# A change to a kernel

A Trainium2 kernel in raw Bass for eight cores. Each change is traced through the code before it is run; then its result is given, and at the end why.

## The inputs

From the reference program:

~~~python
D_MODEL = 2048
BATCH = 8
SEQ = 2048
DEPTH = 1
M_HEADS = 4
M_DH = 256
M_W = M_HEADS * M_DH
CONV_K = 4
CHUNK = 64
A_HEADS = 8
A_NOPE = 128
A_ROPE = 64
A_DV = 128
A_DQK = A_NOPE + A_ROPE
A_W = A_HEADS * A_DV
Q_LORA = 512
KV_LORA = 512
ROPE_THETA = 10000.0
Q_BLOCK = 128
N_MEM = 256
C_HEADS = 4
C_DH = 256
C_W = C_HEADS * C_DH
N_BRANCH = 3
EPS = 1e-6
IN_SPLITS = (2 * M_W, M_W, M_W, M_W, M_HEADS, M_HEADS,
             Q_LORA, KV_LORA, A_ROPE, A_W,
             C_W, C_W,
             N_BRANCH * D_MODEL)
IN_DIM = sum(IN_SPLITS)
kernel_name = "hybrid_mlstm_mla_memory_gated"
def setup_inputs(seed: int = 0) -> dict:
    key = jax.random.key(seed)
    ks = jax.random.split(key, 24)
    f32 = jnp.float32
    def nrm(k, shape, fan_in):
        return jax.random.normal(k, shape, f32) * (fan_in ** -0.5)
    def gain(k, shape):
        return 1.0 + 0.02 * jax.random.normal(k, shape, f32)
    x = jax.random.normal(ks[0], (BATCH, SEQ, D_MODEL), f32)
    mem = jax.random.normal(ks[1], (BATCH, N_MEM, D_MODEL), f32)
    start = jax.random.randint(ks[2], (BATCH, 1), 0, 4096, dtype=jnp.int32)
    positions = start + jnp.arange(SEQ, dtype=jnp.int32)[None, :]
    return {
        "x": x,
        "mem": mem,
        "positions": positions,
        "w_in": nrm(ks[3], (DEPTH, D_MODEL, IN_DIM), D_MODEL),
        "b_igate": 0.1 * jax.random.normal(ks[4], (DEPTH, M_HEADS), f32),
        "b_fgate": 3.0 + 3.0 * jax.random.uniform(ks[5], (DEPTH, M_HEADS), f32),
        "conv_w": nrm(ks[6], (DEPTH, CONV_K, 2 * M_W), CONV_K),
        "conv_b": 0.02 * jax.random.normal(ks[7], (DEPTH, 2 * M_W), f32),
        "mh_norm": gain(ks[8], (DEPTH, M_W)),
        "cq_norm": gain(ks[9], (DEPTH, Q_LORA)),
        "w_uq": nrm(ks[10], (DEPTH, Q_LORA, A_HEADS * A_DQK), Q_LORA),
        "ckv_norm": gain(ks[11], (DEPTH, KV_LORA)),
        "w_ukv": nrm(ks[12], (DEPTH, KV_LORA, A_HEADS * (A_NOPE + A_DV)), KV_LORA),
        "mem_norm": gain(ks[13], (DEPTH, D_MODEL)),
        "w_mem_kv": nrm(ks[14], (DEPTH, D_MODEL, 2 * C_W), D_MODEL),
        "w_br_m": nrm(ks[15], (DEPTH, M_W, D_MODEL), M_W),
        "w_br_a": nrm(ks[16], (DEPTH, A_W, D_MODEL), A_W),
        "w_br_c": nrm(ks[17], (DEPTH, C_W, D_MODEL), C_W),
        "w_out": nrm(ks[18], (DEPTH, D_MODEL, D_MODEL), D_MODEL),
        "norm": gain(ks[19], (DEPTH, D_MODEL)),
        "final_norm": gain(ks[20], (D_MODEL,)),
    }
~~~

## The kernel

This version passes the check below. Parts that the changes do not touch are left out, as marked.

~~~python
import math
import contextlib
import itertools
import numpy as np
import concourse.bass as bass
import concourse.mybir as mybir
from concourse.bass_utils import run_bass_kernel_spmd
F32 = mybir.dt.float32
BF16 = mybir.dt.bfloat16
I32 = mybir.dt.int32
AF = mybir.ActivationFunctionType
ALU = mybir.AluOpType
S = 2048
# ... lines 14 to 23 left out
MM = 0.2133
# ... lines 25 to 35 left out
class FW:
# ... lines 37 to 65 left out
    def wait_res(self, e, res):
# ... lines 67 to 101 left out
    def op(self, e, fn, reads=(), writes=(), accs=()):
        self._deps(e, reads, writes, accs)
        ins = fn(self.eng[e])
        self.cnt[e] += 1
        ins.then_inc(self.sem[e], 1)
        self._mark(e, e, self.cnt[e], reads, writes, accs)
    def dma(self, q, out, in_, reads=(), writes=(), accs=()):
        self._deps(q, reads, writes, accs)
        d = self.dq[q]
        i = d["i"]
        d["i"] = (i + 1) % len(d["sems"])
        key = (q, i)
        if d["vals"][i]:
            self.wait(q, key, d["vals"][i])
        ins = self.eng[q].dma_start(out=out, in_=in_)
        d["vals"][i] += 16
        ins.then_inc(d["sems"][i], 16)
        self._mark(q, key, d["vals"][i], reads, writes, accs)
# ... lines 120 to 129 left out
        self.mem, self.h, self.a, self.b = mem, h, a, b
# ... lines 131 to 134 left out
class Mem:
    def __init__(self, nc, lo, hi):
        self.nc, self.free, self.tomb, self.n = nc, [(lo, hi)], [], 0
    def alloc(self, name, shape, dt, n=1, top=False):
        sz = int(np.prod(shape[1:])) * (2 if dt == BF16 else 4)
        sz = (sz + 31) // 32 * 32
        fit = [i for i, (a, b) in enumerate(self.free) if b - a >= sz]
        assert fit, ("no room for", name, sz, self.free)
        i = fit[-1] if top else fit[0]
        a, b = self.free.pop(i)
        if top:
            t0 = b - sz
            rest = [(a, t0)]
        else:
            t0 = a
            rest = [(a + sz, b)]
        self.free[i:i] = [x for x in rest if x[1] > x[0]]
        inh = {}
        for (ta, tb, ev) in self.tomb:
            if ta < t0 + sz and t0 < tb:
                for k, v in ev.items():
                    inh[k] = max(inh.get(k, 0), v)
        self.n += 1
        h = self.nc.alloc_sbuf_tensor_at("%s_%d" % (name, self.n), list(shape), dt, offset=t0)
        return Tile(self, h, t0, t0 + sz, n, inh)
    def release(self, *tiles):
        for t in tiles:
            ev = {}
            for r in t.rs:
                for dd in (r.w, r.r):
                    for k, v in dd.items():
                        ev[k] = max(ev.get(k, 0), v)
            self.tomb = [x for x in self.tomb if not (t.a <= x[0] and x[1] <= t.b)]
            self.tomb.append((t.a, t.b, ev))
            self.free.append((t.a, t.b))
        self.free.sort()
        out = []
        for a, b in self.free:
            if out and out[-1][1] == a:
                out[-1] = (out[-1][0], b)
            else:
                out.append((a, b))
        self.free = out
class Ring:
    def __init__(self, items):
        self.items, self.i = list(items), 0
    def next(self):
        x = self.items[self.i % len(self.items)]
        self.i += 1
        return x
def build():
# ... lines 186 to 219 left out
    KRT_d = dscr("KRT", [128, S])
# ... lines 221 to 224 left out
    QRT_d = dscr("QRT", [512, S])
# ... lines 226 to 233 left out
    def dr(*key):
        if key not in dres:
            dres[key] = Res()
        return dres[key]
    with contextlib.ExitStack() as es:
        fw = FW(nc, es)
        mem = Mem(nc, 16512, 229344)
        banks = [(es.enter_context(nc.psum_tensor("bk%d" % i, [128, 512], F32)), Bank()) for i in range(8)]
        DB = Ring(banks[0:4])
        SB = banks[2:8]
        def b16(bk, k):
            return bk[:].bitcast(BF16).rearrange("p (k n) -> p k n", k=k)
        def mm(bk, r_bk, o, lhsT, rhs, start, stop, reads):
            fw.op("pe", lambda e: e.matmul(bk[o] if not isinstance(o, bass.AP) else o, lhsT=lhsT, rhs=rhs, start=start, stop=stop),
                  reads=reads, writes=[r_bk])
        def act(out, in_, func, reads, writes, accs=(), **kw):
            fw.op("act", lambda e: e.activation(out=out, in_=in_, func=func, **kw), reads=reads, writes=writes, accs=accs)
        def copy(eng, out, in_, reads, writes, accs=()):
            if eng == "act":
                fw.op("act", lambda e: e.copy(out=out, in_=in_), reads=reads, writes=writes, accs=accs)
            else:
                fw.op(eng, lambda e: e.tensor_copy(out=out, in_=in_), reads=reads, writes=writes, accs=accs)
        def tt(eng, out, in0, in1, op, reads, writes, accs=()):
            fw.op(eng, lambda e: e.tensor_tensor(out=out, in0=in0, in1=in1, op=op), reads=reads, writes=writes, accs=accs)
        def ts(eng, out, in0, s1, s2, op0, op1, reads, writes, accs=()):
            fw.op(eng, lambda e: e.tensor_scalar(out=out, in0=in0, scalar1=s1, scalar2=s2, op0=op0, op1=op1) if op1 is not None else
                  e.tensor_scalar(out=out, in0=in0, scalar1=s1, scalar2=None, op0=op0), reads=reads, writes=writes, accs=accs)
        def stt(out, in0, sc, in1, op0, op1, reads, writes, accs=()):
# ... lines 262 to 275 left out
        def evac_copy(out, in_, reads, writes, accs=()):
            alt[0] += 1
            copy("act" if alt[0] % 2 else "dve", out, in_, reads, writes, accs)
        def tiles(name, cnt, shape, dt, **kw):
            return [mem.alloc("%s%d" % (name, i), shape, dt, **kw) for i in range(cnt)]
        marks = set()
        RC = Res()
        identb = mem.alloc("identb", [128, 128], BF16)
        identf = mem.alloc("identf", [128, 128], F32)
        mneg = mem.alloc("mneg", [128, 128], BF16)
# ... lines 286 to 378 left out
        P = {}
        def p0_gen():
# ... lines 381 to 399 left out
            def step(x=None, c=None):
# ... lines 401 to 407 left out
                if c:
                    which, t_, bk, r_bk = c
# ... lines 410 to 542 left out
        def trig_gen():
# ... lines 544 to 579 left out
            for k, t in enumerate((a_, c_, m_)):
                fw.dma("sp", TRG_d[k], t[:], reads=[t.r], writes=[dr("TRG", k)])
            mem.release(cst, post, a_, c_, m_, ang, rr)
        def trig_spread():
            cosT = P["cos"] = mem.alloc("cosT", [128, S], F32, n=4)
            sinT = P["sin"] = mem.alloc("sinT", [128, S], F32, n=4)
            for dst, ks in ((cosT, COSK), (sinT, SINK)):
                for j in range(4):
                    fw.dma("sp", dst[32 * j:32 * j + 32, :].rearrange("p (g q) -> p g q", g=4), TRG_d[ks[j]].rearrange("(g f) q -> f g q", g=4),
                           reads=[dr("TRG", ks[j])], accs=dst.rs)
        def p1_gen():
            DB.items = banks[:]
            cqnT, ckvnT = P["cqnT"], P["ckvnT"]
            ob = Ring(tiles("ob", 6, [128, S], BF16, n=2))
# ... lines 594 to 597 left out
            def rotate(o, tb, bk, r_bk):
                cols = slice(tb * 512, (tb + 1) * 512)
                t1, t2 = t1s.next(), t1s.next()
                tt("dve", t1[:], bk[:, 0:512], cosT[:, cols], ALU.mult, [r_bk, cosT.rs[tb]], [t1.r])
                tt("dve", t2[0:64, :], bk[64:128, 0:512], sinT[64:128, cols], ALU.mult, [r_bk, sinT.rs[tb]], [t2.r])
                tt("dve", t2[64:128, :], bk[0:64, 0:512], sinT[0:64, cols], ALU.mult, [r_bk, sinT.rs[tb]], [], [t2.r])
                tt("pool", o[:, cols], t1[:], t2[:], ALU.add, [t1.r, t2.r], *half(o, tb))
# ... lines 605 to 609 left out
            for hh in range(8):
# ... lines 611 to 618 left out
                if hh == 1:
                    P["p0_end"]()
                    P["sing"] = True
                    for _ in P["tg"]:
# ... lines 623 to 625 left out
                    t1s = Ring(tiles("ro", 4, [128, 512], F32))
                fw.dma("sp", KNT_d[hh * 128:(hh + 1) * 128, :], o[:], reads=o.rs, accs=[dr("KNT", hh)])
            w_done("uk")
            w = w_get("uv")
            for tp in range(NT // 2):
                o = ob.next()
                for u in range(4):
                    t_ = 2 * tp + u // 2
                    yield from tm_unit(w.sub(4 * (u % 2), 4), 512, lambda kc: ckvnT[:, kc, t_ * 128:(t_ + 1) * 128], [ckvnT.rs[t_ // 4]],
                                       lambda bk, r_bk: part_v(o, u, bk, r_bk), q=4)
                fw.dma("sp", VA_d[:, :, 2 * tp:2 * tp + 2, :].rearrange("h p t c -> p h (t c)"), o[:].rearrange("p (h t) -> p h t", h=8), reads=o.rs, accs=[dr("VA")])
            w_done("uv")
            mem.release(ckvnT)
            w = w_get("kr")
            kro = ob.next()
            for tb in range(4):
# ... lines 642 to 648 stand in the diff
                o3 = [ob.next() for _ in range(3)]
                for tb in range(4):
                    cols = slice(tb * 512, (tb + 1) * 512)
                    for ci in ((2, 0, 1) if pr or tb else (0, 1, 2)):
                        o = o3[ci]
                        def ev(bk, r_bk):
                            if ci == 2:
                                rotate(o, tb, bk, r_bk)
                            else:
                                copy("act", o[:, cols], bk[:, 0:512], [r_bk], *half(o, tb))
                        yield from fm_unit(wb, ci * 128, 128, lambda kc: cqnT[:, kc, cols], [cqnT.rs[tb]], ev, q=4)
                    if tb % 2:
                        c = slice(tb * 512 - 512, tb * 512 + 512)
                        for ci in range(2):
# ... lines 663 to 670 stand in the diff
            P["kmT"] = mem.alloc("kmT", [128, 8, 256], BF16)
            P["vm"] = mem.alloc("vm", [128, 2, 4, 260], BF16)
            fw.op("dve", lambda e: e.memset(P["vm"][:, :, :, 256:257], 2.0), writes=[P["vm"].r])
            P["e16"] = Ring(tiles("e16_", 6, [128, 516], BF16))
            P["e32"] = Ring(tiles("e32_", 2, [128, 512], F32))
# ... lines 676 to 683 left out
            DB.items = banks[0:2]
            marks.add("MLA")
        def gmh_load(h):
            fw.dma("sp", P["gmh"][h % 2][:], gmh_d[:, h * 256:(h + 1) * 256], writes=[P["gmh"][h % 2].r])
        def silu2_evac(bk, r_bk, dst_d, dkey):
            th, o = P["e32"].next(), P["e16"].next()
            act(th[:], bk[:, 0:512], AF.Tanh, [r_bk], [th.r], scale=0.5)
# ... lines 691 to 695 left out
        def gate_block(name, dst_d, dname, blk):
            w = w_get(name)
            for ci in range(4):
# ... lines 699 to 701 left out
                for tb in range(4):
                    yield from fm_unit(w, ci * 128, 128, lambda kc: hcol(kc, tb), rhg(tb),
                                       lambda bk, r_bk: silu2_evac(bk, r_bk, dst_d[row:row + 128, tb * 512:(tb + 1) * 512], dr(dname, blk * 4 + ci, tb)))
                marks.add("%s%d" % (dname, blk * 4 + ci))
            w_done(name)
        def me_block(j):
# ... lines 708 to 713 left out
            else:
                for t_ in range(2):
                    yield from tm_unit(w, 512, lambda kc: memnT[:, kc, t_ * 128:(t_ + 1) * 128], [memnT.r],
                                       lambda bk, r_bk: evac_copy(P["vm"][:, t_, 2 * (j - 2):2 * (j - 2) + 2, 0:256], bk[:, 0:512].rearrange("p (h c) -> p h c", h=2), [r_bk], [], [P["vm"].r]))
            w_done("me%d" % j)
            if j == 3:
                mem.release(memnT)
        def qk_block(h):
            if h == 0:
                P["pre"] = Ring(tiles("pre", 3, [128, 516], F32))
                P["y"] = Ring(tiles("y", 3, [128, 512], F32))
# ... lines 725 to 728 left out
            for ci in range(4):
# ... lines 730 to 733 left out
                nxt = P["pre"].next()
                fw.op("dve", lambda e: e.memset(nxt[:, 0:3], 0.0), writes=[nxt.r])
                for tb in range(4):
                    def ev(bk, r_bk):
                        p, y, o = nxt, P["y"].next(), P["e16"].next()
                        copy("act", p[:, 3:515], bk[:, 0:512], [r_bk], [], accs=[p.r])
                        act(y[:], bk[:, 0:512], AF.Identity, [r_bk, cw.r, cb.r], [y.r], scale=cw[:, j, 3:4], bias=cb[:, j:j + 1])
                        if tb < 3:
                            nx2 = P["pre"].next()
                            copy("act", nx2[:, 0:3], bk[:, 509:512], [r_bk], [nx2.r])
# ... lines 744 to 747 left out
                        def late(dst=dst, nm=nm, jj=jj, tb=tb):
                            act(p[:, 0:512], y[:], AF.Tanh, [y.r], [p.r], scale=0.5)
                            stt(o[:, 0:512], p[:, 0:512], 1.0, y[:], ALU.add, ALU.mult, [p.r, y.r], [o.r])
                            fw.dma("sp", dst[2 * tb:2 * tb + 2, :, jj, :].rearrange("c p t -> p c t"), o[:, 0:512].rearrange("p (c t) -> p c t", c=2), reads=[o.r], accs=[dr(nm, tb)])
# ... lines 752 to 754 left out
                    for v in fm_unit(w, ci * 128, 128, lambda kc: hcol(kc, tb), rhg(tb), lambda bk, r_bk: box.append(ev(bk, r_bk))):
                        yield 0.7 * v
                    nxt = box[0]
# ... lines 758 to 760 left out
            if h == 3:
                mem.release(P["cw"], P["cb"], *P["pre"].items, *P["y"].items)
        def v_block(jv):
            bif = P["bif"]
            w = w_get("v%d" % jv)
            for t_ in range(NT):
                if t_ == 8:
# ... lines 768 to 771 left out
                for u in range(2):
                    h = 2 * jv + u
                    def ev(bk, r_bk):
                        evac_copy(ov[:, u, 0:256], bk[:, 0:256], [r_bk], [], [o.r])
                        tt("dve", GIF[:, h:8:4, t_], bk[:, 256:258], bif[:, h:8:4], ALU.add, [r_bk, bif.r], [], accs=[r_gif])
                    yield from tm_unit(w, 258, lambda kc: htile(kc, t_), [rh[t_]], ev, c0=258 * u)
# ... lines 778 to 783 stand in the diff
            w = w_get("oz%d" % h)
            for t_ in range(NT):
                if t_ == 8:
                    yield from inner("oz%d" % h)
                def ev(bk, r_bk):
                    th, o = P["e32"].next(), P["e16"].next()
                    act(th[:], bk[:, 0:512], AF.Tanh, [r_bk], [th.r], scale=0.5)
                    stt(th[:, 256:512], th[:, 256:512], 1.0, bk[:, 256:512], ALU.add, ALU.mult, [th.r, r_bk], [th.r])
                    stt(th[:, 0:256], th[:, 0:256], 1.0, th[:, 256:512], ALU.add, ALU.mult, [th.r], [th.r])
                    tt("pool", o[:, 0:256], th[:, 0:256], gmh[:], ALU.mult, [th.r, gmh.r], [o.r])
                    fw.dma("sp", MG_d[t_ * 128:(t_ + 1) * 128, h * 256:(h + 1) * 256], o[:, 0:256], reads=[o.r], accs=[dr("MG", t_ // 2)])
# ... lines 795 to 801 stand in the diff
                gmh_load(h + 2)
            if h == 3:
                mem.release(*P["gmh"])
        def cq_block(blk):
            w = w_get("cq%d" % blk)
            for ci in range(4):
                row = (blk * 4 + ci) * 128
                for tb in range(4):
                    def ev(bk, r_bk):
                        o = P["e16"].next()
                        evac_copy(o[:, 0:512], bk[:, 0:512], [r_bk], [o.r])
                        fw.dma("sp", CQT_d[row:row + 128, tb * 512:(tb + 1) * 512], o[:, 0:512], reads=[o.r], accs=[dr("CQT", blk * 4 + ci, tb)])
                    yield from fm_unit(w, ci * 128, 128, lambda kc: hcol(kc, tb), rhg(tb), ev)
            w_done("cq%d" % blk)
        def cz_block(blk):
            w = w_get("cz%d" % blk)
            for t_ in range(NT):
                yield from tm_unit(w, 512, lambda kc: htile(kc, t_), [rh[t_]],
                                   lambda bk, r_bk: silu2_evac(bk, r_bk, CZ_d[t_ * 128:(t_ + 1) * 128, blk * 512:(blk + 1) * 512], dr("CZ", t_ // 4)))
                if blk == 1 and t_ % 4 == 3:
                    marks.add("CZ%d" % (t_ // 4))
            wst["last"] = w.t
            w_done("cz%d" % blk)
        def mid_gen():
            for nm in [x for x in MIX + LAST if x[:2] != "me"]:
                if nm == LAST[-1]:
                    mem.release(ws[1 - wloaded[nm].slot])
# ... lines 829 to 834 left out
                elif k == "cz":
                    yield from cz_block(j)
                elif k == "cq":
                    yield from cq_block(j)
                else:
# ... lines 840 to 878 stand in the diff
            def tick():
                for x in list(todo):
                    x[0] -= 1
                    if x[0] <= 0:
# ... lines 883 to 889 stand in the diff
                def f1():
                    copy("dve", hi[:], acc[:], [acc.r], [hi.r])
# ... lines 892 to 900 stand in the diff
                    o = has.next()
                    tt("dve", o[:], u[:], rb[:], ALU.mult, [u.r, rb.r], [o.r])
                    fw.dma("sp", HAT_d[qb // 2, :, h, (qb % 2) * 512:(qb % 2) * 512 + 512], o[:], reads=[o.r], accs=[dr("HAT", qb // 2)])
                later(1, f1)
                later(4, f2)
                later(5, f3)
# ... lines 907 to 949 stand in the diff
                        loads_az(h + 1)
            while todo:
                tick()
# ... lines 953 to 961 stand in the diff
            Bt, Gt, tmpg = [T(n, [128, 64], F32) for n in ("Bt", "Gt", "tmpg")]
            btT = T("btT", [64, 128], F32)
            misc = bub = bob = Ring(SB)
            GIv = GIF[:, 0:4, :].rearrange("p h t -> p (h t)")
            GFv = GIF[:, 4:8, :].rearrange("p h t -> p (h t)")
            ts("dve", Mneg[:], maskf[:], -1.0, 30000.0, ALU.add, ALU.mult, [maskf.r], [Mneg.r])
            act(tmpg[:], GFv, AF.Exp, [r_gif], [tmpg.r], scale=-1.0)
# ... lines 969 to 971 left out
            mm(bk, r_bk, (slice(None), slice(0, 64)), maskf[:], tmpg[:], True, True, [tmpg.r, maskf.r])
            ts("dve", Bt[:], bk[:, 0:64], -1.0, None, ALU.mult, None, [r_bk], [Bt.r])
            bk2, r_bk2 = misc.next()
            mm(bk2, r_bk2, (slice(None), slice(0, 64)), onesf[:], tmpg[:], True, True, [tmpg.r, RM])
# ... lines 976 to 978 left out
            tt("dve", tmpg[:], Gt[:], At[:], ALU.add, [Gt.r, At.r], [tmpg.r])
            act(WS[:], tmpg[:], AF.Exp, [tmpg.r], [WS.r])
            bk3, r_bk3 = misc.next()
            fw.op("pe", lambda e: e.transpose(out=bk3[0:64, 0:128], in_=Bt[:], identity=identf[:]), reads=[Bt.r, RC], writes=[r_bk3])
            copy("act", btT[:], bk3[0:64, 0:128], [r_bk3], [btT.r])
# ... lines 984 to 989 stand in the diff
            hrs = tiles("hr", 2, [128, 4, 258], F32, top=True)
            hts = tiles("hmt", 2, [128, 1024], BF16, top=True)
            q2s = tiles("mq", 2, [128, 8, 256], BF16, top=True)
            k2s = tiles("mk", 2, [128, 8, 256], BF16, top=True)
            v2s = tiles("mv", 3, [128, 4, 258], BF16, top=True)
# ... lines 995 to 1000 left out
            stm = Ring(tiles("stm", 2, [128, 16], F32, top=True))
            PTs = tiles("PT", 2, [128, 4, 128], BF16)
            def loads(cp):
                i = cp % 2
                fw.dma("sp", q2s[i][:], MQT_d[cp], reads=[dr("MQT", cp // 2)], writes=[q2s[i].r])
                fw.dma("sp", k2s[i][:], MKT_d[cp], reads=[dr("MKT", cp // 2)], writes=[k2s[i].r])
            def loads_v(c):
                if c < 16:
                    fw.dma("sp", v2s[c % 3][:].rearrange("p a b -> p (a b)"), MV_d[c * 128:(c + 1) * 128, :], reads=[dr("MV", c // 2)], writes=[v2s[c % 3].r])
            def loads_g(c):
                if c < 16:
                    fw.dma("sp", g2s[c % 2][:], MG_d[c * 128:(c + 1) * 128, :], reads=[dr("MG", c // 2)], writes=[g2s[c % 2].r])
            def loads_b(c):
                if c < 16:
                    fw.dma("sp", B2s[c % 3][:].rearrange("p a b -> p (a b)"), BH_d[c:c + 1].rearrange("o a b -> o (a b)").partition_broadcast(128), reads=[dr("BH")], writes=[B2s[c % 3].r])
            def P1d(c):
                B2, DT = B2s[c % 3], DTs[c % 2]
                Av = At[:].rearrange("p (h t) -> p h t", h=4)[:, :, c:c + 1].to_broadcast([128, 4, 128])
                tt("pool", DT[:], B2[:], Mneg[:].unsqueeze(1).to_broadcast([128, 4, 128]), ALU.add, [B2.r, Mneg.r], [DT.r])
                tt("pool", DT[:], DT[:], Av, ALU.add, [DT.r, At.r], [DT.r])
            def P1e(c):
                i, o = (c // 2) % 2, slice((c % 2) * 128, (c % 2) * 128 + 128)
                q2, B2, EB, DT, qe = q2s[i], B2s[c % 3], EBs[c % 3], DTs[c % 2], qes[c % 3]
                act(EB[:], B2[:], AF.Exp, [B2.r], [EB.r])
                act(DT[:], DT[:], AF.Exp, [DT.r], [DT.r])
                if c > 0:
                    for k in range(2):
                        tt("pool", qe[:, :, k, :], q2[:, :, o].rearrange("p (h k) t -> p h k t", k=2)[:, :, k, :], EB[:], ALU.mult, [q2.r, EB.r], [qe.r])
                loads_b(c + 3)
            def P1s(c):
                i, o = (c // 2) % 2, slice((c % 2) * 128, (c % 2) * 128 + 128)
                q2, k2, DT, PT = q2s[i], k2s[i], DTs[c % 2], PTs[c % 2]
                bs, r_bs = misc.next()
                for h in range(4):
                    for k in range(2):
                        mm(bs, r_bs, (slice(None), slice(h * 128, (h + 1) * 128)), k2[:, 2 * h + k, o], q2[:, 2 * h + k, o], k == 0, k == 1, [k2.r, q2.r])
                tt("dve", PT[:], bs[:].rearrange("p (h t) -> p h t", h=4), DT[:], ALU.mult, [r_bs, DT.r], [PT.r])
            def P1k(c):
# ... lines 1039 to 1042 left out
                for k in range(8):
                    fw.op("pe", lambda e: e.transpose(out=btb[:, k, :], in_=k2[:, k, o], identity=identb[:]), reads=[k2.r, RC], writes=[r_bt])
                WSv = WS[:].rearrange("p (h t) -> p h t", h=4)[:, :, c:c + 1].to_broadcast([128, 4, 256])
                tt("dve", kw[:], bt[:].bitcast(BF16).rearrange("p (h d) -> p h d", h=4), WSv, ALU.mult, [r_bt, WS.r], [kw.r])
# ... lines 1047 to 1146 left out
        def c_gen():
# ... lines 1148 to 1156 left out
            def loads(si):
                h, qb = steps[si]
# ... lines 1159 to 1164 left out
            def scores(si):
                h, qb = steps[si]
# ... lines 1167 to 1195 left out
            Ps = Ring(tiles("Pc", 4, [128, 512], BF16, top=True))
            yield 1.0
            nxt = scores(0)
            yield 1.0
            turns = []
            for si, (h, qb) in enumerate(steps):
# ... lines 1202 to 1204 left out
                if si + 1 < 16:
                    nxt = scores(si + 1)
# ... lines 1207 to 1221 left out
                if h == 3:
                    turns += range(4 * qb, 4 * qb + 4)
                if h == 2:
                    if qb < 3:
                        yield ("need", "CZ%d" % (qb + 1))
                    loads_z(4 * qb + 4)
                    loads_z(4 * qb + 5)
                if h == 3:
                    loads_z(4 * qb + 6)
                    loads_z(4 * qb + 7)
            yield 1.5
            while turns:
                turn(turns.pop(0))
                yield 1.2
            marks.add("HC1")
            mem.release(kmT, vm, *cqs, *czs.items, *Ps.items, *rds.items, *hcs, *hos.items)
        def d_gen():
            mem.release(wst["last"], *P["e16"].items, *P["e32"].items)
# ... lines 1240 to 1253 left out
            def bload():
                u = ld["b"]
                if u >= len(units):
                    return
                ld["b"] += 1
                th, c, b = units[u]
                t = wb[u % 4]
                fw.dma("pool", t[:].rearrange("p a b -> p (a b)"), wGB_d[c, b, :, 16:24, :].rearrange("p a b -> p (a b)"), writes=[t.r])
            def hload(th, b):
                nm, src = (("HMT", HMT_d), ("HAT", HAT_d), ("HCT", HCT_d))[b]
                o = hb[b][:].rearrange("p a b c -> p (a b c)" if b != 1 else "p a b -> p (a b)")
                i = src[th].rearrange("p a b -> p (a b)")
                for j in range(4):
                    c = slice(j * 2048, (j + 1) * 2048)
                    hq.append(lambda c=c, j=j: fw.dma("act", o[:, c], i[:, c], reads=[dr(nm, th)], writes=[hb[b].r] if j == 0 else [], accs=[hb[b].r] if j else []))
            hq = []
            def gate_unit(u, ring):
# ... lines 1271 to 1273 left out
                for tb in range(2):
                    bk, r_bk = DB.next()
                    for kc in range(16):
                        mm(bk, r_bk, (slice(None), slice(None)), w[:, kc, :], hcol(kc, 2 * th + tb), kc == 0, kc == 15, [w.r] + rhg(2 * th + tb))
                        if kc % 8 == 7:
                            yield 8 * MM
                    sg = ring.next()
                    act(sg[:], bk[:], AF.Tanh, [r_bk], [sg.r], scale=0.5)
                    gates[u].append(sg)
# ... lines 1283 to 1290 stand in the diff
            hload(0, 1)
            for u in range(LA):
                for i, v in enumerate(gate_unit(u, sring)):
# ... lines 1294 to 1299 stand in the diff
            acc = tiles("acc", 2, [128, 512], F32)
            merged = [mem.alloc("mer0", [128, 16, 1024], BF16), None]
            wo, gfin = [None] * 4, None
            def wo_load(n4, t):
                wo[n4] = t
                fw.dma("pool", t[:].rearrange("p a b -> p (a b)"), wOUT_d[n4].rearrange("p a b -> p (a b)"), writes=[t.r])
            for u, (th, c, b) in enumerate(units):
                if (th, c, b) == (1, 0, 0):
                    for r in rh[0:8]:
                        for dd in (r.w, r.r):
                            for k, v in dd.items():
                                hTs[0].r.r[k] = max(v, hTs[0].r.r.get(k, 0))
                    mem.release(hTs[0])
# ... lines 1313 to 1315 left out
                if u == LA:
                    sg4 = tiles("sh", 4, [128, 512], F32)
                    mem.release(*sgs)
                    sgs = sg4
                    wo0 = mem.alloc("wo0", [128, 16, 512], BF16)
                    sring = Ring(sgs)
# ... lines 1322 to 1324 left out
                sg2 = gates.pop(u)
                for tb in range(2):
                    cols = slice(tb * 512, (tb + 1) * 512)
                    bk, r_bk = DB.next()
                    for kc in range(8):
                        mm(bk, r_bk, (slice(None), slice(None)), w[:, kc, :], (hb[0][:, 2 * tb:2 * tb + 2, kc, :] if b == 0 else hb[1][:, kc, cols] if b == 1 else hb[2][:, 4 * tb:4 * tb + 4, kc, :]), kc == 0, kc == 7, [w.r, hb[b].r])
                    sg, a = sg2[tb], acc[tb]
                    if b == 0:
                        stt(a[:], sg[:], 1.0, bk[:], ALU.add, ALU.mult, [sg.r, r_bk], [a.r])
                    else:
                        t = tmps.next()
                        stt(t[:], sg[:], 1.0, bk[:], ALU.add, ALU.mult, [sg.r, r_bk], [t.r])
                        if b == 1:
                            tt("pool", a[:], a[:], t[:], ALU.add, [a.r, t.r], [a.r])
                        else:
                            tt("pool", merged[th][:, c, cols], a[:], t[:], ALU.add, [a.r, t.r], [], accs=[merged[th].r])
                    yield 8 * MM
                bload()
                if th == 0 and c == 15:
                    hload(1, b)
                    while hq:
                        hq.pop(0)()
                if th == 1 and c == 15 and b < 2:
                    mem.release(hb[b])
                    wo_load(1 + b, mem.alloc("wo%d" % (1 + b), [128, 16, 512], BF16))
            for r in rh[8:16]:
                for dd in (r.w, r.r):
                    for k, v in dd.items():
                        hTs[1].r.r[k] = max(v, hTs[1].r.r.get(k, 0))
            mem.release(hTs[1])
            wo3 = mem.alloc("wo3", [128, 16, 512], BF16)
            mem.release(hb[2], *wg, *wb, *sgs, *tmps.items, *acc)
            gfin = mem.alloc("gfin", [128, D], F32)
            xts = Ring(tiles("xo", 6, [128, D], F32, n=4))
# ... lines 1359 to 1374 left out
            def ofin(t):
                xt = cur.pop(t)
                r_s = sto.rs[t]
                c = t * 8
                act(jo[:], xt[:], AF.Square, xt.rs, [jo.r, r_s], scale=1.0 / math.sqrt(D), accum_out=sto[:, c:c + 1])
# ... lines 1380 to 1383 left out
            def osq(t, n4):
                xt, c = cur[t], t * 8
                n = slice(n4 * 512, (n4 + 1) * 512)
                act(jo[:, n], xt[:, n], AF.Square, [xt.rs[n4]], [jo.r, sto.rs[t]], scale=1.0 / math.sqrt(D), accum_out=sto[:, c + n4:c + n4 + 1])
            def olast(t):
# ... lines 1389 to 1391 left out
                for n4 in range(4):
# ... lines 1393 to 1395 left out
                    tt("dve", yt[:, n], xt[:, n], gfin[:, n], ALU.mult, [xt.rs[n4], gfin.r], [yt.rs[n4]])
                    if n4 == 1:
                        tt("dve", sto[:, c + 4:c + 5], sto[:, c:c + 1], sto[:, c + 1:c + 2], ALU.add, [r_s], [r_s])
                    if n4 == 2:
                        stt(sto[:, c + 4:c + 5], sto[:, c + 4:c + 5], EPS, sto[:, c + 2:c + 3], ALU.add, ALU.add, [r_s], [r_s])
                    yield 16 * MM
                act(sto[:, c + 5:c + 6], sto[:, c + 3:c + 4], AF.Ln, [r_s], [r_s], bias=sto[:, c + 4:c + 5])
                act(sto[:, c + 5:c + 6], sto[:, c + 5:c + 6], AF.Exp, [r_s], [r_s], scale=-0.5)
                for n4 in range(4):
# ... lines 1405 to 1407 left out
                    else:
                        act(yt[:, n], yt[:, n], AF.Copy, [yt.rs[n4], r_s], [yt.rs[n4]], scale=sto[:, c + 5:c + 6])
# ... lines 1410 to 1417 left out
            for n4 in range(4):
                for t in range(4):
                    ounit(t, n4)
                    yield 16 * MM
            for t in range(4):
                ofin(t)
            for t in range(4, NT - 1):
                for n4 in range(4):
                    ounit(t, n4)
                    yield 16 * MM
                ofin(t)
            yield from olast(NT - 1)
        def dense_all():
            yield from p0_gen()
# ... lines 1432 to 1438 stand in the diff
                if st["gen"] is None:
                    if st["i"] >= len(sides) or sides[st["i"]][1] not in marks:
                        return False
                    st["gen"], st["ratio"] = sides[st["i"]][0](), sides[st["i"]][2]
                    st["i"] += 1
                    st["d"] = st["s"] = 0.0
                if st["need"] is not None:
                    if st["need"] not in marks:
                        return False
                    st["need"] = None
# ... lines 1449 to 1453 left out
                if isinstance(v, tuple):
                    st["need"] = v[1]
# ... lines 1456 to 1458 left out
        for v in dense_all():
            if isinstance(v, tuple):
                while v[1] not in marks:
                    assert side_step() or v[1] in marks, v
# ... lines 1463 to 1476 left out
def prep_shared(inp):
# ... lines 1478 to 1481 left out
    for h in range(4):
        blocks.append(np.concatenate([O_QK + h * 256 + ar(256), O_QK + 1024 + h * 256 + ar(256)]))
    for h in range(4):
        blocks.append(np.concatenate([O_O + h * 256 + ar(256), O_Z + h * 256 + ar(256)]))
# ... lines 1486 to 1494 left out
    for pr in range(4):
        a, b = 2 * pr * 192, (2 * pr + 1) * 192
        cols = [a + ar(128), b + ar(128), a + 128 + x1, b + 128 + x1, a + 128 + x2, b + 128 + x2]
        uq.append(_tile_w(w_uq[:, np.concatenate(cols)]))
# ... lines 1499 to 1540 left out
def kernel(**inputs):
# ... lines 1542 to 1548 left out
    res = run_bass_kernel_spmd(nc, in_maps, core_ids=list(range(8)))
    return np.stack([np.asarray(r["out"], np.float32) for r in res.results], axis=0)
~~~

## The check

Each version is built for the chip and then run in the instruction-level simulator with its race detector on. The run must end, and the outputs must be finite and agree with the reference within bounds. A version can fail by a data race, a semaphore race, a deadlock, NaN or inf, wrong values, a read of memory that it has not written, or a refusal by the build. The simulator fills memory that was never written with NaN and refuses most reads of bytes that still belong to an earlier tile. The race detector takes semaphore waits and drains, with what follows from them, as order. Queue order serves between TensorE's matmuls and transposes, except in the row-tile case below; on another engine it does not order a compute instruction's write after an earlier compute instruction's read, whatever the distance. It also counts as data races, when nothing orders them, two engines on one PSUM bank and 32-partition quadrant, reads included; two matmuls from different row tiles of one tiling mode into one bank and quadrant; and two Pool instructions in which different Q7 cores both read or both write the same 16 partitions, the cores being counted from each operand's start partition. A wait on an engine's compute instruction covers its earlier compute instructions. Most reads of SBUF or PSUM bytes last written under another tensor's name are refused, padding included.

## Change 1, to the kernel above

~~~diff
--- before.py
+++ after.py
@@ -642,7 +642,6 @@
                 yield from fm_unit(w, 0, 128, lambda kc: hcol(kc, tb), rhg(tb), lambda bk, r_bk: rotate(kro, tb, bk, r_bk))
             fw.dma("sp", KRT_d, kro[:], reads=kro.rs, accs=[dr("KRT")])
             w_done("kr")
-            marks.add("MLA0")
             w = w_get("uq")
             for pr in range(4):
                 wb = w.sub(4 * pr, 4)
@@ -663,8 +662,6 @@
                             hh = 2 * pr + ci
                             fw.dma("sp", QNT_d[hh * 128:(hh + 1) * 128, c], o3[ci][:, c], reads=[o3[ci].rs[tb // 2]], accs=[dr("QNT", hh)])
                         fw.dma("sp", QRT_d[pr * 128:(pr + 1) * 128, c], o3[2][:, c], reads=[o3[2].rs[tb // 2]], accs=[dr("QRT", pr)])
-                if pr == 0:
-                    marks.add("UQ0")
             paced["on"] = True
             w_done("uq")
             mem.release(cosT, sinT, cqnT, *ob.items, *t1s.items)
@@ -778,6 +775,7 @@
                 fw.dma("sp", MV_d[t_ * 128:(t_ + 1) * 128, jv * 516:(jv + 1) * 516], o[:, 0:516], reads=[o.r], accs=[dr("MV", t_ // 2)])
             w_done("v%d" % jv)
             if jv == 1:
+                marks.add("V1")
                 mem.release(bif)
         def oz_block(h):
             gmh = P["gmh"][h % 2]
@@ -795,7 +793,7 @@
                 yield from tm_unit(w, 512, lambda kc: htile(kc, t_), [rh[t_]], ev)
                 if h == 3:
                     marks.add("MG%d" % t_)
-                    if t_ == 3:
+                    if t_ == 1:
                         marks.add("ML")
             w_done("oz%d" % h)
             if h < 2:
@@ -840,39 +838,36 @@
                     yield from {"qk": qk_block, "v": v_block, "oz": oz_block}[k](j)
         def mla_gen():
             SC = 1.0 / math.sqrt(192.0)
-            krs = tiles("kr", 2, [128, S], BF16, top=True)
+            yield ("need", "MLA")
+            kr = mem.alloc("kr", [128, S], BF16, top=True)
             qns = tiles("qn", 2, [128, S], BF16, top=True)
             qrs = tiles("qr", 2, [128, S], BF16, top=True)
             kns = tiles("kn", 2, [128, S], BF16, top=True)
-            vxs = tiles("vx", 1, [128, 16, 128], BF16, top=True)
-            for i in range(2):
-                fw.op("dve", lambda e: e.memset(krs[i][:], 0.0), writes=[krs[i].r])
-                for lo in (32 * i, 64 + 32 * i):
-                    fw.dma("sp", krs[i][lo:lo + 32, :], KRT_d[lo:lo + 32, :], reads=[dr("KRT"), krs[i].r] if lo == 32 * i else [dr("KRT")], accs=[krs[i].r])
+            vxs = tiles("vx", 2, [128, 16, 128], BF16, top=True)
+            for lo, src in ((0, 0), (32, 64), (64, 32), (96, 96)):
+                fw.dma("sp", kr[lo:lo + 32, :], KRT_d[src:src + 32, :], reads=[dr("KRT")], accs=[kr.r])
             def loads_qk(h):
                 i = h % 2
-                if i == 0:
-                    pr = h // 2
-                    fw.dma("sp", qrs[pr % 2][:], QRT_d[pr * 128:(pr + 1) * 128, :], reads=[dr("QRT", pr)], writes=[qrs[pr % 2].r])
+                pr = h // 2
+                for g in range(4):
+                    src = pr * 128 + 64 * (g % 2) + 32 * i
+                    fw.dma("sp", qrs[i][32 * g:32 * g + 32, :], QRT_d[src:src + 32, :], reads=[dr("QRT", pr)], writes=[qrs[i].r] if g == 0 else [], accs=[qrs[i].r] if g else [])
                 fw.dma("sp", kns[i][:], KNT_d[h * 128:(h + 1) * 128, :], reads=[dr("KNT", h)], writes=[kns[i].r])
                 fw.dma("sp", qns[i][:], QNT_d[h * 128:(h + 1) * 128, :], reads=[dr("QNT", h)], writes=[qns[i].r])
                 fw.dma("sp", vxs[i][:], VA_d[h], reads=[dr("VA")], writes=[vxs[i].r])
             def loads_az(h):
                 i = h % 2
                 fw.dma("sp", azs[i][:], AZT_d[h * 128:(h + 1) * 128, :], reads=[dr("AZT", h, tb) for tb in range(4)], writes=[azs[i].r])
-            yield ("need", "UQ0")
             loads_qk(0)
-            yield ("need", "MLA")
-            vxs += tiles("vxb", 1, [128, 16, 128], BF16, top=True)
             azs = tiles("az", 2, [128, S], BF16, top=True)
-            Ps = Ring(tiles("Pa", 4, [128, 512], BF16, top=True))
+            Ps = Ring(tiles("Pa", 8, [128, 512], BF16, top=True))
             accs_ = Ring(tiles("den", 2, [128, 512], F32, top=True))
             us = Ring(tiles("ua", 2, [128, 512], F32, top=True))
             his = Ring(tiles("hia", 1, [128, 512], BF16, top=True))
             los = Ring(tiles("loa", 1, [128, 512], BF16, top=True))
             rbs = Ring(tiles("rba", 1, [128, 512], F32, top=True))
             has = Ring(tiles("ha", 2, [128, 512], BF16, top=True))
-            SBk, POk, DNk = Ring(SB[0:2] + SB[5:6]), Ring(SB[2:4]), SB[4]
+            SBk, POk = Ring(SB[0:2] + SB[4:6]), Ring(SB[2:4])
             todo = []
             def later(n, f):
                 todo.append([n, f])
@@ -883,7 +878,7 @@
                         todo.remove(x)
                         x[1]()
             def finish(h, qb, acc, po, r_po):
-                dn, r_dn = DNk
+                dnk = []
                 hi, lo, u, rb = his.next(), los.next(), us.next(), rbs.next()
                 cols = slice(qb * 512, (qb + 1) * 512)
                 az = azs[h % 2]
@@ -892,9 +887,12 @@
                     tt("pool", lo[:], acc[:], hi[:], ALU.subtract, [acc.r, hi.r], [lo.r])
                     tt("dve", u[:], po[:, 0:512], az[:, cols], ALU.mult, [r_po, az.r], [u.r])
                 def f2():
+                    dnk.append(SBk.next())
+                    dn, r_dn = dnk[0]
                     mm(dn, r_dn, (slice(None), slice(None)), twob[:], hi[:], True, False, [hi.r, RM])
                     mm(dn, r_dn, (slice(None), slice(None)), twob[:], lo[:], False, True, [lo.r, RM])
                 def f3():
+                    dn, r_dn = dnk[0]
                     act(rb[:], dn[:], AF.Ln, [r_dn], [rb.r])
                     act(rb[:], rb[:], AF.Exp, [rb.r], [rb.r], scale=-1.0)
                 def f4():
@@ -907,43 +905,53 @@
                 later(7, f4)
             yield ("need", "AZT0")
             loads_az(0)
-            for h in range(8):
+            groups = [(h, qb, kq) for h in range(8) for qb in range(4) for kq in range(qb + 1)]
+            accd = {}
+            def emit_S(h, qb, kq):
                 i = h % 2
-                qn, qr, kn, vx, kr = qns[i], qrs[(h // 2) % 2], kns[i], vxs[i], krs[i]
-                for qb in range(4):
+                qn, qr, kn = qns[i], qrs[i], kns[i]
+                if kq == 0:
+                    accd[h, qb] = accs_.next()
+                acc = accd[h, qb]
+                its = []
+                for k in range(4 * kq, 4 * kq + 4):
+                    n = (4 * qb + 4 - max(k, 4 * qb)) * 128
+                    its.append((k, n, slice(4 * qb * 128 + 512 - n, 4 * qb * 128 + 512), slice(k * 128, (k + 1) * 128), SBk.next()))
+                for k, n, qc, kc_, (bs, r_bs) in its:
+                    mm(bs, r_bs, (slice(None), slice(0, n)), kn[:, kc_], qn[:, qc], True, False, [kn.r, qn.r])
+                for k, n, qc, kc_, (bs, r_bs) in its:
+                    hf = slice(64 * (k % 2), 64 * (k % 2) + 64)
+                    mm(bs, r_bs, (slice(None), slice(0, n)), kr[hf, kc_], qr[hf, qc], False, kq < qb, [kr.r, qr.r])
+                if kq == qb:
+                    for k, n, qc, kc_, (bs, r_bs) in its:
+                        mm(bs, r_bs, (slice(None), slice(0, 128)), identb[:], mneg[:], False, True, [RC, mneg.r])
+                res = []
+                for k, n, qc, kc_, (bs, r_bs) in its:
+                    p = Ps.next()
+                    act(p[:, 0:n], bs[:, 0:n], AF.Exp, [r_bs], [p.r], scale=SC)
+                    if k == 0:
+                        copy("dve", acc[:], p[:], [p.r], [acc.r])
+                    else:
+                        o = 512 - n
+                        tt("dve", acc[:, o:512], acc[:, o:512], p[:, 0:n], ALU.add, [acc.r, p.r], [acc.r])
+                    res.append((k, p, n))
+                return res
+            nxt = emit_S(*groups[0])
+            yield 7 * MM
+            for gi, (h, qb, kq) in enumerate(groups):
+                cur_ = nxt
+                if gi + 1 < len(groups):
+                    nxt = emit_S(*groups[gi + 1])
+                    yield 6 * MM
+                if kq == 0:
                     po, r_po = POk.next()
-                    acc = accs_.next()
-                    nkt = 4 * qb + 4
-                    def emit_S(kt):
-                        q_lo = max(kt, 4 * qb)
-                        n = (4 * qb + 4 - q_lo) * 128
-                        q0 = q_lo * 128
-                        kc_ = slice(kt * 128, (kt + 1) * 128)
-                        bs, r_bs = SBk.next()
-                        mm(bs, r_bs, (slice(None), slice(0, n)), kn[:, kc_], qn[:, q0:q0 + n], True, False, [kn.r, qn.r])
-                        dg = kt >= 4 * qb
-                        mm(bs, r_bs, (slice(None), slice(0, n)), kr[:, kc_], qr[:, q0:q0 + n], False, not dg, [kr.r, qr.r])
-                        if dg:
-                            mm(bs, r_bs, (slice(None), slice(0, 128)), identb[:], mneg[:], False, True, [RC, mneg.r])
-                        p = Ps.next()
-                        act(p[:, 0:n], bs[:, 0:n], AF.Exp, [r_bs], [p.r], scale=SC)
-                        if kt == 0:
-                            copy("dve", acc[:], p[:], [p.r], [acc.r])
-                        else:
-                            o = 512 - n
-                            tt("dve", acc[:, o:512], acc[:, o:512], p[:, 0:n], ALU.add, [acc.r, p.r], [acc.r])
-                        return p, n
-                    q = [emit_S(0), emit_S(1)]
+                vx = vxs[h % 2]
+                for k, p, n in cur_:
+                    mm(po, r_po, (slice(None), slice(512 - n, 512)), vx[:, k, :], p[:, 0:n], k == 0, k == 4 * qb + 3, [vx.r, p.r])
                     tick()
-                    yield 4 * MM
-                    for kt in range(nkt):
-                        if kt + 2 < nkt:
-                            q.append(emit_S(kt + 2))
-                        p, n = q.pop(0)
-                        mm(po, r_po, (slice(None), slice(512 - n, 512)), vx[:, kt, :], p[:, 0:n], kt == 0, kt == nkt - 1, [vx.r, p.r])
-                        tick()
-                        yield 3 * MM * n / 512
-                    finish(h, qb, acc, po, r_po)
+                    yield MM * n / 512
+                if kq == qb:
+                    finish(h, qb, accd.pop((h, qb)), po, r_po)
                     if qb == 0 and h + 1 < 8:
                         yield ("need", "AZT%d" % (h + 1))
                         loads_qk(h + 1)
@@ -953,9 +961,8 @@
                 yield 0.3
             marks.add("HA0")
             marks.add("HA1")
-            mem.release(*krs, *qns, *qrs, *kns, *vxs, *azs, *Ps.items, *accs_.items, *us.items, *his.items, *los.items, *rbs.items, *has.items)
+            mem.release(kr, *qns, *qrs, *kns, *vxs, *azs, *Ps.items, *accs_.items, *us.items, *his.items, *los.items, *rbs.items, *has.items)
         def mlstm_gen():
-            yield ("need", "ML")
             T = lambda nm, s, d, **k: mem.alloc(nm, s, d, **k)
             At, WS = [T(n, [128, 64], F32) for n in ("At", "WS")]
             Mneg = T("Mneg", [128, 128], F32)
@@ -984,6 +991,7 @@
             for h in range(4):
                 fw.dma("sp", BH_d[:, h, :], btT[h * 16:(h + 1) * 16, :], reads=[btT.r], accs=[dr("BH")])
             mem.release(Bt, Gt, tmpg, btT)
+            yield ("need", "ML")
             hm2 = tiles("hm", 1, [128, 8, 256], BF16, top=True)
             Cf = T("Cf", [128, 4, 2, 258], F32, n=4)
             Cbs = tiles("Cb", 2, [128, 4, 2, 258], BF16, n=4, top=True)
@@ -1283,8 +1291,6 @@
                 gload()
             sring = Ring(sgs)
             wb = [mem.alloc("wb%d" % i, [128, 8, 128], BF16) for i in range(4)]
-            for _ in range(4):
-                bload()
             yield ("need", "HM1")
             hb = [mem.alloc("hb0", [128, 4, 8, 256], BF16), mem.alloc("hb1", [128, 8, 1024], BF16), P["hb2"]]
             hload(0, 0)
@@ -1294,6 +1300,7 @@
                     if i % 2 == 0:
                         hq.pop(0)()
                     yield v
+                bload()
             yield ("need", "HC1")
             DB.items = banks[:]
             tmps = Ring(tiles("tm", 2, [128, 512], F32))
@@ -1432,7 +1439,7 @@
             yield from p1_gen()
             yield from mid_gen()
             yield from d_gen()
-        sides = [(mla_gen, "MLA0", 0.38), (mlstm_gen, "ML", 0.34), (c_gen, "CZ0", 0.7)]
+        sides = [(mla_gen, "MLA", 0.345), (mlstm_gen, "V1", 0.34), (c_gen, "CZ0", 0.7)]
         st = {"gen": None, "i": 0, "d": 0.0, "s": 0.0, "ratio": 1.0, "need": None}
         def side_step():
             while True:
~~~

### Trace

1. The diff in order.
- p1_gen drops the marks "MLA0" and "UQ0".
- v_block adds mark "V1" after v1. oz_block sets "ML" at t_ == 1 instead of 3.
- mla_gen start: one `kr` tile replaces two zero-padded ones and is filled in four 32-row DMAs. `qrs` is loaded per head in four row groups, two `vx` tiles are made at once, and `Ps` grows from 4 to 8.
- Banks: the score ring becomes SB[0:2]+SB[4:6], four banks. The dedicated denominator bank `DNk` is gone, and f2 takes `SBk.next()`.
- The attention loop becomes groups of four key tiles, with rope matmuls on 64-row halves.
- mlstm_gen: "need ML" moves below the gate preparation.
- d_gen: `bload` moves into the gate loop.
- `sides`: new start marks and one new ratio.

2. Rope layout. Do the 64-row halves hold matching features? prep_shared orders the third block a-x1, b-x1, a-x2, b-x2, in rows 0, 32, 64, 96. `kr` copies (0,0),(32,64),(64,32),(96,96), giving x1,x2,x1,x2, since the old code used KRT rows 0/64 for head a and 32/96 for head b. For head i, `src = pr*128 + 64*(g % 2) + 32*i` gives x1,x2,x1,x2. For head 1 with g=3 the source is row 96, b-x2. Both halves contract x1 with x1 and x2 with x2. The K=64 operands start at partition 0 or 64 on both sides. Every row of `kr` and `qrs` is written before the first read, and the reads list kr.r and qr.r.

3. Row tiles and banks. Do two half matmuls from different row tiles meet in one bank? In a group, k=0..3 take four consecutive entries of a four-item ring, so four different banks. Each gets one half matmul, between full-array ones. When the ring shifts, a bank's next half matmul may use the other row half, but the Exp that reads the bank (`act(p[:, 0:n], bs[:, 0:n], AF.Exp, [r_bs]...)`) lies between, and the next write to r_bs depends on it. No pair from step 1's rope change is left open.

4. `Ps` with 8 slots. Group 0 takes 0..3 and group 1 takes 4..7. Group 2 is emitted at gi=1, after group 0's four PV matmuls were emitted, so slots 0..3 carry their readers. `accs_` has two tiles. (0,0) takes the first, (0,1) the second, and (0,2) the first again at gi=2, when group 3 is emitted. f1, which reads acc (0,0) into `hi` and `lo`, fires at the first tick of gi=1, before that. This closes.

5. The shared denominator bank. With no bank of its own, is the sum read before the ring gives that bank away? The delays are `later(1, f1)`, `later(4, f2)`, `later(5, f3)`, `later(7, f4)`. `tick()` runs once per PV matmul, four per group, and fires an entry when its count reaches 0.
- The preamble emits group 0 = (0,0,0), ring draws 0..3.
- gi=0: emit group 1 = (0,1,0), draws 4..7. Four PV ticks. kq == qb, so finish(0,0) queues 1, 4, 5, 7.
- gi=1: emit group 2 = (0,1,1), draws 8..11. Tick 1 fires f1. Tick 4 fires f2, whose `dnk.append(SBk.next())` is draw 12, item 0, which is SB[0]. Its two matmuls write the denominators there.
- gi=2: the first statement is `nxt = emit_S(*groups[3])`, group (0,2,0), draws 13, 14, 15, 16, items 1, 2, 3, 0. So k=3 gets SB[0] again, with n=512 and `start=True`.

6. Does anything hold the k=3 matmul back until f3 has read? f3 has not been emitted: it waits for tick 5, the first PV tick of gi=2, after emit_S. r_dn then has no reader recorded after f2's write. The next writer is on the same TensorE queue, and matmuls complete in program order, so SB[0] holds scores of (0,2,0,k=3) in all 512 columns. The PSUM page of the Trainium skill states that a `first_mm` matmul overwrites what it addresses, so nothing of the denominator stays.

7. What f3 gets. It runs `act(rb[:], dn[:], AF.Ln, [r_dn], [rb.r])` after the group's matmuls and Exp. It waits on the last recorded writer, so this is an ordered read of wrong data, not a race. The denominator is a doubled sum of exponentials and thus positive. The scores are raw q·k sums over 192 features, not scaled by SC and of both signs. Ln of the negative ones gives NaN, Exp(-NaN) stays NaN, and `tt("dve", o[:], u[:], rb[:], ...)` puts it into HAT, which the branch projection and final norm carry to every column of the row.

8. Other trips. finish always follows four ticks of a diagonal group, so f2 always falls on the last tick of the next group and f3 on the first tick of the one after, with a four-draw emit_S between. A middle case, finish(3,1): the draw of f2 is j, and the emit takes j+1..j+4, where j+4 equals j modulo 4. Where the overwriting group is diagonal, only columns 0:128 are replaced, with masked scores, negative in the masked part. Only the last finish, run by the closing `while todo: tick()`, is spared, along with a finish that has no group left to emit.

9. mlstm. GIF is written by v0 and v1, and "V1" follows v1. The order in MIX is left out, as are the lines that need "MG%d" before later gate loads. "ML" at t_=1 leaves MG chunks 0 and 1 emitted. The printed lines show no fault.

10. d_gen. Are `wb` tiles written before their use? `bload()` sits in the loop over LA gate units, so one load follows each; the value of LA and the lines around it are left out. Space in mla: kr saves 4096 bytes and Ps adds 4096, so the sum stays level. Fragmentation cannot be formed from the printed lines.

11. Weighing. The bank reuse of steps 5 to 8 is fixed by emission order and occurs on every schedule, from the first query block on. The accesses are ordered, so the detector has nothing to report and the run goes on to its end. The forecast is NaN from Ln of negative scores, with finite wrong values only if Ln of a negative came out finite.

Verdict before the run: it produces NaN or inf (chance of passing: 4 in 100).

### Result

The version produced NaN or inf.

~~~text
NonfiniteError: dt.float32@bk2_set:[[512, 128], [1, 512]]_acted has 32836 nan elements, 50.103759765625%
~~~

## Trying a fix

Steps 5 to 7: bk2 is SB[0], where f3 takes Ln of scores; 32836 of 65536 elements are NaN. f3 must run before the next emit_S. Step 4 missed a sibling: (h,1,0) overwrites acc (h-1,3) before f1, so f1 must run inside finish.

~~~diff
--- before.py
+++ after.py
@@ -900,7 +900,7 @@
                     tt("dve", o[:], u[:], rb[:], ALU.mult, [u.r, rb.r], [o.r])
                     fw.dma("sp", HAT_d[qb // 2, :, h, (qb % 2) * 512:(qb % 2) * 512 + 512], o[:], reads=[o.r], accs=[dr("HAT", qb // 2)])
-                later(1, f1)
+                f1()
                 later(4, f2)
-                later(5, f3)
+                later(4, f3)
                 later(7, f4)
             yield ("need", "AZT0")
~~~

Entries of one tick fire in list order, so f3 follows f2 and reads the bank before emit_S draws again. The hi and lo tiles stay safe: f2 fires on the fourth tick, before any later finish. The single rb tile is next written on tick 8, after f4 on tick 7. No tile or bank is added. What remains is allocation space and the detector's view of the half-row matmuls, neither reached by the first run. Chance of passing: 83 in 100.

The patched version passed the check.

The run confirms both moves together; neither was tested alone, and the patched version was not run on a chip. The patch cures both reuses and keeps the groups, the eight `Pa` tiles and the shared bank. It gives up the gaps before `f1` and between `f2` and `f3`. "f1 must run inside finish" is too strong: a third `den` tile would also remove that reuse, if there is room for it. "neither reached by the first run" is false: the build had allocated every tile, and half-row matmuls had run.

## Why change 1 failed

The rule comes from the code: a ring's item keeps its value until the ring comes round, and a recorded dependency protects it for a deferred reader only once that reader has been emitted. Before the change `DNk = SB[4]` lay outside the score ring, and a query block took a `den` tile only after the ticks of the block between had fired `f1` for the tile's previous holder. A chip would be harmed too: the denominator is overwritten in program order, whatever Ln returns for a negative input (not run).

The trace in hindsight. Steps 5 to 7 decided it, and their draws recount correctly. Step 4 is false in "This closes" for `accs_`: it tested only (0,0). The finish of (0,3) is queued at gi=9. At gi=10 the emission of (1,1,0) draws the tile of (0,3), since draws run (0,3), (1,0), (1,1) over two tiles, and copies over it before the first tick fires `f1`. That second fault would give wrong finite sums (not run alone). The patched version lacks it, since `finish` calls `f1()` at once. Step 11 is likely false in "the run goes on to its end": the error names an activated read of the bank. The result settles that Ln of these scores gives NaN in the simulator. Steps 9 and 10 rested partly on left-out lines.

To carry over. When a dedicated buffer is folded into a ring and its reader is deferred, count the draws emitted between its write and its read, and repeat the count for every ring across the head boundary, where a query block of only one group stands between two others.
